# A change to a kernel

A Trainium2 kernel in raw Bass. Each change is traced through the code before it is run; then its result is given, and at the end why.

## The inputs

From the reference program:

~~~python
D_MODEL = 2048
BATCH = 1
SEQ = 512
DEPTH = 1
N_MIXERS = 4
N_SWA = (DEPTH + 3) // N_MIXERS
N_RWKV = (DEPTH + 2) // N_MIXERS
N_MLSTM = (DEPTH + 1) // N_MIXERS
N_FOX = DEPTH // N_MIXERS
SWA_HEAD_DIM = 64
SWA_HEADS = D_MODEL // SWA_HEAD_DIM
SWA_KV_HEADS = SWA_HEADS // 8
SWA_GROUP = SWA_HEADS // SWA_KV_HEADS
SWA_WIDTH = SWA_HEADS * SWA_HEAD_DIM
SWA_KV_WIDTH = SWA_KV_HEADS * SWA_HEAD_DIM
SWA_IN = 2 * SWA_WIDTH + 2 * SWA_KV_WIDTH
SWA_WINDOW = 128
SWA_BLOCK = 128
REL_BUCKETS = 32
REL_MAX_DIST = 128
RWKV_HEAD_DIM = 64
RWKV_HEADS = D_MODEL // RWKV_HEAD_DIM
RWKV_DECAY_LORA = 96
RWKV_AAA_LORA = 96
RWKV_N_MIX = 6
MLSTM_HEADS = 8
MLSTM_V_DIM = D_MODEL // MLSTM_HEADS
MLSTM_QK_DIM = MLSTM_V_DIM // 2
MLSTM_QK_WIDTH = MLSTM_HEADS * MLSTM_QK_DIM
MLSTM_V_WIDTH = MLSTM_HEADS * MLSTM_V_DIM
MLSTM_IN = 2 * MLSTM_QK_WIDTH + 3 * MLSTM_V_WIDTH + 2 * MLSTM_HEADS
MLSTM_CHUNK = 128
FOX_HEAD_DIM = 64
FOX_HEADS = D_MODEL // FOX_HEAD_DIM
FOX_BLOCK = 128
def setup_inputs(seed=0):
    out = dict(first_inputs(seed))
    for name, value in second_inputs(seed + 1).items():
        if name != "x":
            out[name + "_2"] = value
    return out
def setup_inputs(seed=0):
    import zlib
    import numpy as np
    out = dict(_drawn_inputs(seed))
    spreads = {}
    factors = {'swa_norm': 4.766,
     'swa_q_gain': 8.0,
     'swa_k_gain': 8.0,
     'swa_sinks': 8.0,
     'attn_norm_w_2': 4.489,
     'diff_subln_w_2': 7.967,
     'mla_q_norm_w_2': 8.0,
     'mla_kv_norm_w_2': 8.0,
     'final_norm_w_2': 2.865}
    for name, (base, spread) in spreads.items():
        noise = np.random.default_rng([zlib.crc32(name.encode()), seed]).standard_normal(out[name].shape)
        drawn = base * np.exp(spread * noise) if base else spread * noise
        out[name] = __import__('jax').numpy.asarray(drawn.astype(out[name].dtype))
    for name, factor in factors.items():
        out[name] = (out[name] * factor).astype(out[name].dtype)
    return out
~~~

## The kernel

This version passes the check below. Parts that the changes do not touch are left out, as marked.

~~~python
from contextlib import ExitStack
import math
import numpy as np
import concourse.bass as bass
from concourse import mybir
F32 = mybir.dt.float32
F32R = mybir.dt.float32r
ALU = mybir.AluOpType
ACT = mybir.ActivationFunctionType
AX = mybir.AxisListType
P = 128
D = 2048
S = 512
NT = S // P
KC = D // P
CW = 512
EPS = 1e-6
AHEAD = 3
WARM = 7
HD = 64
KVH = 4
GROUP = 8
SUM_QUARTERS = {4: (1, 0), 5: (1, 1), 6: (1, 2), 8: (1, 3), 12: (1, 7), 13: (1, 8), 20: (1, 11), 23: (1, 14),
                25: (2, 0), 26: (2, 1), 27: (2, 2), 28: (2, 3), 36: (2, 7), 37: (2, 8), 40: (2, 11), 43: (2, 14)}
SKEW = 32
# ... lines 26 to 33 stand in the diff
KEYS = S + META
HEADS = 8
QKD = 64
# ... lines 37 to 53 left out
NTH = {"out1": 0, "k": 1, "v": 2, "out2": 3}
# ... lines 55 to 57 left out
for slot, of in enumerate((("k", 0), ("out1", 0), ("k", 1), ("k", 2), ("out1", 1), ("out1", 2), ("out1", 3), ("k", 3),
                           *(("v", i) for i in range(4)), *(("out2", i) for i in range(4)))):
    SUM_SLOT[of] = slot
SIGNED_AT, META_UNITS = 4 * KC + 1, 104
# ... lines 62 to 68 left out
def alibi_distance():
    q = np.arange(P)[:, None]
    tiles = []
    for j in range(NT):
        rel = P * j + q - np.arange((j + 1) * P)[None, :]
# ... lines 74 to 88 left out
def t5_onehot():
# ... lines 90 to 94 left out
    marks = np.zeros((33, BIAS_W), np.float32)
    marks[bucket[inside], np.nonzero(inside)[0]] = 1.0
    marks[32, ~inside] = 1.0
    return marks
def build(nc, a, out):
    with ExitStack() as ctx:
# ... lines 101 to 111 left out
        def over(name, shape, offset, dt=F32):
            return place(name, shape, dt, offset)[0]
        def sem(name):
            return ctx.enter_context(nc.semaphore(name))
        setA_hi, SETA = place("setA_hi", [P, KC, S], F32R)
        setA_lo = sb("setA_lo", [P, KC, S], F32R)
# ... lines 118 to 123 stand in the diff
        kT_hi = over("kT_hi", [P, S], B_HI + 24576, F32R)
        k_twice = over("k_twice", [P, NT, 2, HD], B_HI + 26624)
        kT_lo = over("kT_lo", [P, S], B_HI + 26624, F32R)
        sm = over("sm", [P, 2, 2, 256], B_HI + 28672)
        w_raw = sb("w_raw", [P, 2, 4, CW])
        w_hi = sb("w_hi", [P, 4, CW], F32R)
        w_lo = sb("w_lo", [P, 4, CW], F32R)
        stage, STAGE = place("stage", [P, NT, CW])
        work, WORK = place("work", [P, NT, CW])
        x_in = over("x_in", [P, NT, CW], WORK)
# ... lines 134 to 145 stand in the diff
        r_x = sb("r_x", [P, NT])
        ss_q = sb("ss_q", [P, 32])
        r_q = sb("r_q", [P, 32])
# ... lines 149 to 157 left out
        gain_2 = sb("gain_2", [P, KC])
        kn, MISC = place("kn", [P, NT, KVH, HD])
        v_nat = sb("v_nat", [P, NT, KVH, HD])
# ... lines 161 to 166 stand in the diff
        xr = over("xr", [P, 2, NT, CW], MISC)
        sm2 = over("sm2", [P, 2, KEYS], MISC)
        p2 = over("p2", [P, 2, 2, KEYS], MISC + 4224)
# ... lines 170 to 201 left out
        metaT = sb("metaT", [P, META_UNITS, META], F32R)
# ... lines 203 to 216 left out
        meta_f = over("meta_f", [P, KC, META], MISC + 16384)
# ... lines 218 to 261 left out
        acc = [ctx.enter_context(nc.psum_tensor(f"acc{t}", [P, CW], F32)) for t in range(NT)]
        sc2 = ctx.enter_context(nc.psum_tensor("sc2", [P, 2 * CW], F32))
        sc = [sc2[:, 0:CW], sc2[:, CW:2 * CW]]
        turn = [ctx.enter_context(nc.psum_tensor(f"turn{t}", [P, CW], F32)) for t in range(2)]
        o_ps = turn[1]
        turn_pair, sc_pair = [turn[0][:], turn[1][:]], sc
# ... lines 268 to 270 left out
        qa_d = nc.dram_tensor("qa_d", (S, HEADS * VD), F32).ap()
        qb_d = nc.dram_tensor("qb_d", (S, HEADS * QB), F32).ap()
        kvb_d = nc.dram_tensor("kvb_d", (KEYS, D), F32).ap()
# ... lines 274 to 286 stand in the diff
        s_bias = sem("s_bias")
        s_var, s_root = sem("s_var"), sem("s_root")
        s_qsq, s_qvar, s_qsqrt = sem("s_qsq"), sem("s_qvar"), sem("s_qsqrt")
# ... lines 290 to 294 left out
        s_tr, s_pT, s_pv, s_o = sem("s_tr"), sem("s_pT"), sem("s_pv"), sem("s_o")
        s_silu, s_og = sem("s_silu"), sem("s_og")
        s_xin, s_x1, s_x1d, s_x1back = sem("s_xin"), sem("s_x1"), sem("s_x1d"), sem("s_x1back")
# ... lines 298 to 304 stand in the diff
        s_st, s_gld, s_zero = sem("s_st"), sem("s_gld"), sem("s_zero")
        s_lam, s_alibi, s_fin_w, s_x1in, s_h2, s_fin = (sem("s_" + n) for n in ("lam", "alibi", "fin_w", "x1in", "h2", "fin"))
        s_qp_hi = sem("s_qp_hi")
# ... lines 308 to 313 left out
        s_block, s_sum2, s_sum3, s_sum4 = (sem(f"s_{n}") for n in ("block", "sum2", "sum3", "sum4"))
# ... lines 315 to 317 left out
        s_lastacc, s_p1, s_x1pair, s_comb = sem("s_lastacc"), sem("s_p1"), sem("s_x1pair"), sem("s_comb")
        class Attend:
            def __init__(self, kind):
# ... lines 321 to 324 left out
                self.ld_qk = [sem(f"s_{kind}_ld_qk{i}") for i in range(2)]
                self.ld_v = [sem(f"s_{kind}_ld_v{i}") for i in range(2)]
                self.full, self.free, self.score, self.m, self.p, self.pv, self.o, self.pT, self.pTm = (
                    sem(f"s_{kind}_{n}") for n in ("full", "free", "score", "m", "p", "pv", "o", "pT", "pTm"))
# ... lines 329 to 338 left out
        x2 = a["x"]
# ... lines 340 to 343 left out
        lows, raws, tiles = [0, 0], [0, 0], [0] * 8
        single = set()
        def load(which, n, singly=False):
# ... lines 347 to 379 left out
        F_LAST = B[35]
# ... lines 381 to 392 left out
        def wait_low(eng, f):
            if kind[f] == SPLIT:
                eng.wait_ge(s_lo, 8 + number[f] + 1)
            elif kind[f] == SUMMED:
                eng.wait_ge(s_wlo, number[f] + 1)
            else:
                eng.wait_ge(s_lastlo, number[f] + 1)
        def w_at(f):
            n = f - F_LAST
            if n < 0 or EARLY_WL <= n < EARLY_WL + 4:
                return w_hi[:, f % 4], w_lo[:, f % 4]
            if n < EARLY_WL:
                return wl_hi[:, n], wl_lo[:, n]
            return we_hi[:, n - 12], we_lo[:, n - 12]
# ... lines 407 to 431 left out
        def stage_of(m, cols=CW):
# ... lines 433 to 442 left out
        def _(sp):
            w_in = a["swa_w_in"].rearrange("(q k p) c -> p q k c", p=P, k=4)
            w_out = a["swa_w_out"].rearrange("(q k p) c -> p q k c", p=P, k=4)
            w_out2 = a["w_out"].rearrange("(q k p) c -> p q k c", p=P, k=4)
            def small(dst, src):
                sp.dma_start(dst, src).then_inc(s_small, 16)
            group = [0]
            def next_slot():
                g = group[0]
                group[0] += 1
                free_slot(sp, g)
                return loads[g][0]
            def load_chunk(w, col, quads=(0, 1, 2, 3)):
                for rows in quads:
                    slot = next_slot()
                    sp.dma_start(w_raw[:, slot], w[:, rows, :, col:col + CW]).then_inc(s_raw[slot], 16)
            def load_tile(f, src):
                slot, i, _ = raw_at[f]
                free_tile(sp, f)
                sp.dma_start(w_raw[:, slot, i], src).then_inc(s_tile[4 * slot + i], 16)
            def load_pair(c, w):
                rows, col = w.rearrange("(k p) c -> k p c", p=P), PAIR_COL[c]
                w_a, w_b = rows[:, :, col:col + CW], rows[:, :, col + CW:col + 2 * CW]
                def sums_there(m):
                    if m % 2 == 0:
                        sp.wait_ge(s_sum2, 32 * (SUM_SLOT[c, m // 2] + 1))
                        sp.wait_ge(s_sum4, 16 * (SUM_SLOT[c, m // 2] + 1))
# ... lines 470 to 488 left out
                for m in range(8):
                    load_tile(B[c] + FIRST + 3 * m, w_a[H2[c][m]])
                    load_tile(B[c] + FIRST + 3 * m + 1, sum_d[c][m, :, 3])
                    load_tile(B[c] + FIRST + 3 * m + 2, w_b[H2[c][m]])
                    if c == "out2" and m >= 4:
# ... lines 494 to 511 stand in the diff
            small(gain_qk[:, 0], a["swa_q_gain"].partition_broadcast(P))
            small(gain_qk[:, 1], a["swa_k_gain"].partition_broadcast(P))
            for i in range(4):
                load_chunk(w_in, i * CW)
            for i in range(4):
                load_chunk(w_in, i * CW + 2560)
            small(gain_2[:], a["attn_norm_w"])
            load_chunk(w_out, 0)
# ... lines 520 to 523 left out
            load_chunk(w_out, 3 * CW, quads=(1, 2, 3))
            for dst, name in ((gain_cq, "mla_q_norm_w"), (gain_ckv, "mla_kv_norm_w"), (cos, "cos"), (sin, "sin"),
                              (cos_m, "cos_m"), (sin_m, "sin_m"), (slopes, "slopes")):
                sp.dma_start(dst[:] if name not in ("cos", "sin") else dst[:].rearrange("p t d -> p (t d)"),
                             a[name]).then_inc(s_small2, 16)
            sp.dma_start(subln[:], a["diff_subln_w"].partition_broadcast(P)).then_inc(s_small2, 16)
            sp.wait_ge(s_row_d, 16)
            sp.dma_start(mask[:], a["mask"]).then_inc(s_small2, 16)
# ... lines 532 to 541 left out
            for j in range(1, 3):
                slot = next_slot()
                sp.dma_start(w_raw[:, slot], w_uq[:, :, j * CW:(j + 1) * CW]).then_inc(s_raw[slot], 16)
            for j in range(2):
                slot = next_slot()
                sp.dma_start(w_raw[:, slot, 0:2], w_ukv[:, :, 2 * j * CW:(2 * j + 1) * CW]).then_inc(s_raw[slot], 16)
                sp.dma_start(w_raw[:, slot, 2:4], w_ukv[:, :, (2 * j + 1) * CW:(2 * j + 2) * CW]).then_inc(s_raw_2nd[j], 16)
# ... lines 549 to 557 left out
            for t in range(NT):
                rows = out[t * P:(t + 1) * P, :].rearrange("p (c w) -> p c w", c=4)
                first = 0 if t < NT - 1 else 2
                sp.wait_ge(s_fin, 2 * t + 1)
                sp.dma_start(rows[:, first:3], h2[:, first:3, t]).then_inc(s_out, 16)
                sp.wait_ge(s_fin, 2 * t + 2)
                sp.dma_start(rows[:, 3], h2_last[:, t]).then_inc(s_out, 16)
            sp.wait_ge(s_out, 16 * (2 * NT + 1))
        @block.tensor
        def _(pe):
            mm = nc.tensor.matmul
            def project(c, k, t, hi, lo, cols=CW, K=KC, kc=None):
# ... lines 570 to 572 left out
                if k == 0 and c == 12:
                    if t >= 2:
                        pe.wait_ge(s_dif, t - 1)
                    else:
                        pe.wait_ge(s_comb, t + 5)
                elif k == 0 and c == 19:
                    if t < 2:
                        pe.wait_ge(s_comb, 8 * NTH["v"] + 7 + t)
                    elif t == 2:
                        pe.wait_ge(s_mevac, 4)
                elif k == 0:
                    pe.wait_ge(s_evac, 4 * E[c] + (t + 2) % 4 + 1 if c == 13 else 4 * E[c] + t + 1)
                rows = slice(t * P, (t + 1) * P)
                kc = k if kc is None else kc
                wh, wl = (w[:, 0:cols] for w in w_at(n))
# ... lines 588 to 594 left out
            def project_meta(m, k, lhs, cols=CW, K=KC, slot=None):
# ... lines 596 to 598 left out
                mm(dst, lhs, w_hi[:, slot, 0:cols], start=(k == 0), stop=False)
                last = mm(dst, lhs, w_lo[:, slot, 0:cols], start=False, stop=(k == K - 1))
                if k == K - 1:
                    last.then_inc(s_meta, 1)
            def turn4(b, bank, tiles):
                pe.wait_ge(s_turn_lo, b + 1)
                for t, tile in enumerate(tiles):
                    last = nc.tensor.transpose(turn[bank][:, t * P:(t + 1) * P], tile, ident[:])
# ... lines 607 to 612 stand in the diff
            pe.sem_inc(DIFF.pv, EARLY)
            pe.wait_ge(s_ident, 2)
# ... lines 615 to 635 stand in the diff
                for t in range(NT):
                    project(0, k, t, setA_hi, setA_lo)
            pe.wait_ge(s_rel, 1)
            pe.wait_ge(s_small, 80)
            mm(sc[0][0:32, 0:BIAS_W], rel[:], marks[:], start=True, stop=True).then_inc(s_row_ps, 1)
            for k in range(KC):
                for t in range(NT):
                    project(1, k, t, setA_hi, setA_lo)
# ... lines 644 to 653 left out
            def scores(g, u):
# ... lines 655 to 657 left out
                pe.wait_ge(s_m, g * UNITS + u + EARLY)
# ... lines 659 to 719 left out
            def product(c, p, i, hi, lo, dst, start, stop):
                wh, wl = w_at(B[c] + p)
# ... lines 722 to 728 left out
            def project_pair(c, straight):
                n, h1, h2 = NTH[c], H1[c], H2[c]
                pe.wait_ge(s_s, 2 * SUM_AT[c] + 4)
                for m in range(8):
                    for j in range(4):
                        p = 4 * m + j
                        wait_low(pe, B[c] + p)
                        for i in range(2):
# ... lines 737 to 741 left out
                            elif j == 2:
                                if m == 0:
                                    pe.wait_ge(s_evac, 4 * E[straight] + 4 + i + 1)
                                product(c, p, i, sx_hi[:, 0, m, top], sx_lo[:, 0, m, top], acc[i][:], m == 0, m == 7)
                            else:
                                if m == 0:
                                    pe.wait_ge(s_evac, 4 * E[straight] + 4 + 2 + i + 1)
                                product(c, p, i, setB_hi[:, h2[m], low], setB_lo[:, h2[m], low], acc[2 + i][:], m == 0, m == 7)
                for m in range(8):
                    for j in range(3):
                        p = FIRST + 3 * m + j
                        wait_low(pe, B[c] + p)
                        for i in range(2):
# ... lines 755 to 761 left out
                            else:
                                if m == 0:
                                    pe.wait_ge(s_w, 2 * n + i + 1)
                                product(c, p, i, sy_hi[:, 1, m, top], sy_lo[:, 1, m, top], acc[i][:], m == 0, m == 7)
            project_pair("out1", 9)
            def x1_turn(b, signal, count, src):
                if b % 4 == 0:
                    pe.wait_ge(signal, count)
                f = b % 4
                turn4(b, f % 2, [src[:, t, f * P:(f + 1) * P] for t in range(NT)])
            for k in range(KC):
                if k == 4:
                    pe.wait_ge(s_comb, 2)
                if 4 <= k < 8:
                    x1_turn(32 + k - 4, s_x1, 2, xr[:, 0])
                if 8 <= k < 12:
                    x1_turn(36 + k - 8, s_x1, 3, xr[:, 1])
                if k >= 12:
# ... lines 780 to 792 stand in the diff
                if 4 <= k < 8:
                    x1_turn(44 + k - 4, s_x1, 4, stage)
                if k == 8:
                    pe.wait_ge(s_turn_lo, 44 + EARLY)
                if k >= 12:
                    pe.wait_ge(s_turn_lo, 44 + (k - 12) + 1 + EARLY)
                kc = X1_ORDER[k]
                for t in range(NT):
                    if t == NT - 1:
                        project_meta(0, k, meta_window(4 * kc + 1), 320)
                    project(13, k, t, setA_hi, setA_lo, 320, kc=kc)
            for k in range(KC):
                for t in range(NT):
                    project(14, k, t, setA_hi, setA_lo)
# ... lines 807 to 813 left out
            def meta_product(c, p, unit, start, stop):
                wh, wl = w_at(B[c] + p)
# ... lines 816 to 819 left out
            def project_mid(c):
                n, h1, h2, (X0, X1) = NTH[c], H1[c], H2[c], banks_of[c]
                for m in range(8):
                    for j in range(3):
                        p = 3 * m + j
                        wait_low(pe, B[c] + p)
                        for i in range(2):
                            top = slice(i * P, (i + 1) * P)
                            if j == 0:
                                if m == 0 and c == "k":
                                    pe.wait_ge(s_turn_lo, 48 + EARLY)
                                elif m == 0:
                                    pe.wait_ge(s_comb, 8 * NTH["k"] + 5 + i)
                                product(c, p, i, setA_hi[:, h1[m], top], setA_lo[:, h1[m], top], X0[i], m == 0, m == 7)
                                if i == 0:
                                    if m == 0 and c == "k":
                                        pe.wait_ge(s_evac, 4 * E[14] + 4 + 3)
# ... lines 837 to 839 left out
                            elif j == 1:
                                if m == 0 and c == "k":
                                    pe.wait_ge(s_s, 2 * SUM_AT["x"] + 8)
                                    pe.wait_ge(s_evac, 4 * E[14] + 4 + i + 1)
                                elif m == 0:
                                    pe.wait_ge(s_comb, 8 * NTH["k"] + 7 + i)
# ... lines 846 to 1078 left out
            def project_last(n, t):
# ... lines 1080 to 1087 left out
                wh, wl = w_at(F_LAST + n)
# ... lines 1089 to 1100 left out
        def _(act):
            def make_hi(f):
# ... lines 1103 to 1105 left out
                else:
# ... lines 1107 to 1109 left out
                    elif i == 0:
                        act.wait_ge(s_raw[slot], target)
# ... lines 1112 to 1118 left out
                nc.scalar.activation(w_at(f)[0], raw_of(f), ACT.Copy).then_inc(done, 1)
            def split_hi(c, k):
                make_hi(B[c] + k + AHEAD)
            def evacuate(c, scale, end=None, cols=CW, dst=stage):
                end = B[c] + KC if end is None else end
                for n, t in enumerate((2, 3, 0, 1) if c == 12 else range(NT)):
# ... lines 1125 to 1128 left out
                    nc.scalar.activation(dst[:, t, 0:cols], acc[t][:, 0:cols], ACT.Copy,
                                         scale=scale[:, t:t + 1] if scale is not None else 1.0).then_inc(s_evac, 1)
            def evacuate_meta(m, cols=CW):
# ... lines 1132 to 1135 left out
                nc.scalar.activation(sum_of(m)[:, 0:cols], bank[32:32 + rows, 0:cols], ACT.Copy).then_inc(s_mtmp, 1)
# ... lines 1137 to 1144 left out
            def store(c, dst, col, m=None, src=stage, signal=s_st):
                cols = slice(col, col + CW)
                act.wait_ge(s_evac, 4 * E[c] + 8)
                act.dma_start(dst[0:S, :].rearrange("(t p) c -> p t c", p=P)[:, :, cols], src[:]).then_inc(signal, 16)
                if m is not None:
                    store_meta(m, dst, col)
            def turn_hi(b, bank, dst, gain):
                act.wait_ge(s_turned, b + 1)
                nc.scalar.activation(dst, turn[bank][:], ACT.Copy, scale=gain).then_inc(s_turn_hi, 1)
            act.dma_start(w_raw[:, 0, 0], a["swa_w_in"][0:P, 2048:2048 + CW]).then_inc(s_w0, 16)
            act.dma_start(gain_in[:], a["swa_norm"]).then_inc(s_gain_in, 16)
            act.sem_inc(s_evac, 4)
            act.sem_inc(MLA.free, 1)
            act.sem_inc(DIFF.free, 1)
            act.wait_ge(s_ident, 2)
# ... lines 1160 to 1173 stand in the diff
            act.wait_ge(s_row_ps, 1)
            nc.scalar.activation(bias_row[:], sc[0][0:32, 0:BIAS_W], ACT.Copy).then_inc(s_row, 1)
            act.wait_ge(s_row, 1)
            act.dma_start(row_d, bias_row[:].unsqueeze(1).to_broadcast([32, SKEW + 1, BIAS_W])).then_inc(s_row_d, 16)
# ... lines 1178 to 1181 left out
            def weigh(g, u):
                act.wait_ge(s_m, g * UNITS + u + 1 + EARLY)
                act.wait_ge(s_tr, g * UNITS + u + 1)
                first = P if u % NT == 0 else 0
                for h in range(2):
                    nc.scalar.activation(p_w[:, u % 2, h, first:], sm[:, u % 2, h, first:], ACT.Exp,
                                         bias=negm[:, u % 2, h:h + 1], scale=-1.0, accum_out=den[:, u % 2, h:h + 1])
                nc.scalar.activation(sink_e[:, u % 2], sink_d[:, u % 2], ACT.Exp).then_inc(s_p, 1)
            def keep_pT(g, u):
                act.wait_ge(s_tr, g * UNITS + u + 1 + EARLY)
                act.wait_ge(s_pv, g * UNITS + u + 1)
                nc.scalar.activation(pT[:, u % 2].rearrange("p a q -> p (a q)"), turn[0][:], ACT.Copy).then_inc(s_pT, 1)
            def keep_qT(g, b):
                act.wait_ge(s_qturn, g * 5 + b + 1)
                if b == 0:
                    nc.scalar.activation(kT_hi[:], turn[1][:], ACT.Copy).then_inc(s_qhi, 1)
# ... lines 1198 to 1202 left out
            for g in range(4):
                for H in range(32):
# ... lines 1205 to 1219 left out
                    if H == 0:
                        act.wait_ge(s_evac, 4 * E[g + 1] + 8)
# ... lines 1222 to 1229 left out
            def gate_sigmoid(g):
                act.wait_ge(s_evac, 4 * E[g + 5] + 8)
# ... lines 1232 to 1243 left out
            def load_xr(j, t):
                cols, tiles = slice((j + 1) * CW, (j + 2) * CW), slice(t, t + 1)
# ... lines 1246 to 1254 left out
            def split_s(c, b):
# ... lines 1256 to 1258 left out
                nc.scalar.activation(x_hi[:, :, pairs], sf[:, 0:2], ACT.Copy).then_inc(s_shi, 1)
                nc.scalar.activation(y_hi[:, :, pairs], sf[:, 2:4], ACT.Copy).then_inc(s_shi, 1)
            def begin_pair(c, straight, scale=None):
                for t in range(NT):
# ... lines 1263 to 1267 left out
                    nc.scalar.activation(stage[:, t], acc[t][:], ACT.Copy,
                                         scale=scale[:, t:t + 1] if scale is not None else 1.0).then_inc(s_evac, 1)
            def keep_p1(c):
                bank, last = (banks_of[c][0], 21) if c in banks_of else (turn_pair, FIRST - 4)
                for i in range(2):
# ... lines 1273 to 1276 left out
                    nc.scalar.activation(parts_of[c][0][:, i], bank[i], ACT.Copy).then_inc(s_p1, 1)
            def scale_part(c, part, i):
                signal, n = ((s_comb, 8 * NTH[c] + 1 + i), (s_dif, 2 * NTH[c] + 1 + i),
                             (s_comb, 8 * NTH[c] + 7 + i), (s_comb, 8 * NTH[c] + 3 + i))[part]
                t, rows = i + (2 if part in (1, 3) else 0), parts_of[c][part][:, i]
                act.wait_ge(signal, n)
                nc.scalar.activation(rows, rows, ACT.Copy, scale=r_2[:, t:t + 1]).then_inc(s_scaled, 1)
            def store_half(n, src, col, signal):
                act.wait_ge(s_scaled, n)
                act.dma_start(kv_d[0:S, :].rearrange("(t p) c -> p t c", p=P)[:, :, col:col + CW], src[:]).then_inc(signal, 16)
# ... lines 1287 to 1300 left out
            for p in range(AHEAD + 1, PAIR + AHEAD):
                make_hi(B["out1"] + p)
                if p in (18, 20, 22, 24):
                    t = (p - 18) // 2
                    store_x1(0, 1, stage[:], slice(t, t + 1))
# ... lines 1306 to 1309 left out
                    act.wait_ge(s_x1d, 64)
                    act.wait_ge(s_x1sq, 4)
                    keep_p1("out1")
# ... lines 1313 to 1318 stand in the diff
                    store_x1(1, 2, xr[:, 0])
                    for t in range(NT):
# ... lines 1321 to 1337 left out
                if k == 12:
                    act.wait_ge(s_metaF, 1)
                    for n, sign in enumerate((1.0, -1.0)):
                        nc.scalar.activation(metaT[:, SIGNED_AT + n:SIGNED_AT + 32:4], meta_f[:, 0:8], ACT.Copy, scale=sign)
                    nc.scalar.activation(metaT[:, 1:4 * KC:4], meta_f[:], ACT.Copy).then_inc(s_metaH, 1)
# ... lines 1343 to 1360 left out
            for k in range(KC):
# ... lines 1362 to 1367 left out
                if k == 7:
                    act.wait_ge(s_kpe_ps, 1)
                    for f in range(2):
                        last = nc.scalar.activation(ckvmT[:, f, 0:META], sc[0][:, (f + 1) * META:(f + 2) * META], ACT.Copy,
                                                    scale=gain_ckv[:, f:f + 1])
# ... lines 1373 to 1573 left out
            def load_x1_tile(c, t):
                cols, tiles = slice(c * CW, (c + 1) * CW), slice(t, t + 1)
# ... lines 1576 to 1802 left out
        def _(dve):
            V = nc.vector
            def turn_lo(b, bank, dst, hi, gain):
                dve.wait_ge(s_turn_hi, b + 1)
                V.scalar_tensor_tensor(dst, turn[bank][:], gain, hi.bitcast(F32), ALU.mult, ALU.subtract).then_inc(s_turn_lo, 1)
            dve.sem_inc(s_turn_lo, EARLY)
            dve.sem_inc(s_m, EARLY)
            dve.sem_inc(s_qT, EARLY)
            dve.sem_inc(s_o, 1)
            dve.sem_inc(s_mevac, 1)
            for A in (MLA, DIFF):
                dve.sem_inc(A.m, 1)
                dve.sem_inc(A.o, 1)
            V.memset(metaT[:].bitcast(F32), 0.0)
# ... lines 1817 to 1828 stand in the diff
            dve.wait_ge(s_small, 80)
            after(dve, V.tensor_tensor(gain_qk[:, 0], gain_qk[:, 0], gain_qk[:, 1], ALU.mult))
            after(dve, V.tensor_scalar(gain_qk[:, 0], gain_qk[:, 0], HD ** -0.5, None, ALU.mult))
            dve.wait_ge(s_evac, 8)
            k_st = stage[:, :, 0:256]
            after(dve, V.tensor_tensor(work[:, :, 0:256], k_st, k_st, ALU.mult))
            after(dve, V.tensor_reduce(ss_q[:, 0:16].rearrange("p (t h) -> p t h", t=NT),
                                       work[:, :, 0:256].rearrange("p t (h d) -> p t h d", d=HD), AX.X, ALU.add))
            V.tensor_scalar(ss_q[:, 0:16], ss_q[:, 0:16], 1.0 / HD, EPS, ALU.mult, ALU.add).then_inc(s_var, 1)
            V.tensor_copy(v_nat[:], stage[:, :, 256:512].rearrange("p t (h d) -> p t h d", d=HD)).then_inc(s_kn, 1)
            dve.wait_ge(s_root, ROOT_K)
            for t in range(NT):
                last = V.tensor_tensor(kn[:, t], stage[:, t, 0:256].rearrange("p (h d) -> p h d", d=HD),
                                       r_q[:, 4 * t:4 * t + 4].unsqueeze(2).to_broadcast([P, KVH, HD]), ALU.mult)
# ... lines 1843 to 1847 left out
            def low_qT(g, b):
                dve.wait_ge(s_qhi, g * 5 + b + 1)
                if b == 0:
                    V.tensor_tensor(kT_lo[:], turn[1][:], kT_hi[:].bitcast(F32), ALU.subtract).then_inc(s_qT, 1)
# ... lines 1852 to 1856 left out
            def soften(g, u):
# ... lines 1858 to 1868 left out
                V.tensor_tensor(sink_d[:, u % 2], negm[:, u % 2], sink_p[:, u % 2], ALU.subtract).then_inc(s_m, 1)
# ... lines 1870 to 1873 left out
            def keep_o(g, u):
                dve.wait_ge(s_pv, g * UNITS + u + 1 + EARLY)
                hp, j = u // NT, u % NT
                dst = o_nat[:, bass.ds(g, 1), j, hp * P:(hp + 1) * P].rearrange("p o (h d) -> p (o h) d", h=2)
                V.tensor_tensor(dst, o_ps[:, 0:P].rearrange("p (h d) -> p h d", h=2),
                                rden[:, u % 2].unsqueeze(2).to_broadcast([P, 2, HD]), ALU.mult).then_inc(s_o, 1)
# ... lines 1880 to 1941 left out
            def split_s_lo(c, b):
                n, size, sf = 2 * (SUM_AT[c] + b), 2 if c == "x" else 4, sums_of[c]
                pairs = slice(size * b, size * (b + 1))
                x_hi, x_lo, y_hi, y_lo = (mx_hi, mx_lo, my_hi, my_lo) if c == "x" else (sx_hi, sx_lo, sy_hi, sy_lo)
# ... lines 1946 to 2011 left out
            def begin_mid(c):
# ... lines 2013 to 2015 left out
                for i in range(2):
                    product_done(c, 3, i, 23)
                    dve.wait_ge(s_p1, n + i + 1)
                    V.tensor_tensor(c_d[:, i], X1[i], c_p[:, i], ALU.subtract).then_inc(s_v, 1)
                group_lo(c, 26)
                for i in range(2):
                    dve.wait_ge(s_v, n + i + 1)
                    product_done(c, 2, i, 22)
                    V.tensor_tensor(c_w[:, i], acc[i][:], c_d[:, i], ALU.add).then_inc(s_w, 1)
            def end_mid(c, turn=None):
                n, (c_p, c_d, c_w, c_22), (X0, X1) = 8 * NTH[c], parts_of[c], banks_of[c]
                dve.wait_ge(s_w, 2 * NTH[c] + 2)
                for i in range(2):
                    product_done(c, 4, i, 45)
                    V.tensor_tensor(c_p[:, i], X0[i], c_p[:, i], ALU.add).then_inc(s_comb, 1)
                group_lo(c, 48)
                group_lo(c, 49)
                for i in range(2):
                    product_done(c, 5, i, 46)
                    V.tensor_tensor(c_22[:, i], X1[i], c_w[:, i], ALU.add).then_inc(s_comb, 1)
                group_lo(c, 50)
                for i in range(2):
                    V.tensor_tensor(c_d[:, i], X1[i], c_d[:, i], ALU.add).then_inc(s_comb, 1)
                    group_lo(c, 51 + i)
                for i in range(2):
                    dve.wait_ge(s_comb, n + 3 + i)
                    product_done(c, 6, i, 47)
                    V.tensor_tensor(c_w[:, i], acc[i][:], c_w[:, i], ALU.add).then_inc(s_comb, 1)
# ... lines 2044 to 2046 left out
            def last_mid(c):
                c_d, X0 = parts_of[c][1], banks_of[c][0]
                dve.wait_ge(s_comb, 8 * NTH[c] + 8)
                for i in range(2):
                    product_done(c, 7, i, 55)
                    V.tensor_tensor(c_d[:, i], X0[i], c_d[:, i], ALU.subtract).then_inc(s_dif, 1)
# ... lines 2053 to 2062 left out
            for m in range(8):
                for j in range(4):
                    group_lo("out1", 4 * m + j)
                if m == 3:
                    dve.wait_ge(s_evac, 4 * E[9] + 8)
# ... lines 2068 to 2071 left out
            for p in range(FIRST + 4, PAIR):
                group_lo("out1", p)
            end_second("out1")
# ... lines 2075 to 2081 stand in the diff
                turn_lo(b, b % 2, setA_lo[:, kc], setA_hi[:, kc], gain_2[:, kc:kc + 1])
# ... lines 2083 to 2090 stand in the diff
            x1_wholes(0)
            x1_differences(0, 0)
            dve.wait_ge(s_metaH, 1)
            top_hi = metaT[:, 1:4 * 8:4].bitcast(F32)
            V.tensor_tensor(metaT[:, SIGNED_AT + 2:SIGNED_AT + 32:4], meta_f[:, 0:8], top_hi, ALU.subtract)
            V.tensor_tensor(metaT[:, SIGNED_AT + 3:SIGNED_AT + 32:4], top_hi, meta_f[:, 0:8], ALU.subtract)
            V.tensor_tensor(metaT[:, 3:4 * KC:4], meta_f[:], metaT[:, 1:4 * KC:4].bitcast(F32), ALU.subtract).then_inc(s_metaT, 1)
# ... lines 2098 to 2101 left out
            dve.wait_ge(s_evac, 4 * E[12] + 8)
# ... lines 2103 to 2106 left out
            dve.wait_ge(s_metaT, 1)
# ... lines 2108 to 2114 left out
            dve.wait_ge(s_turn_lo, 48 + EARLY)
# ... lines 2116 to 2141 left out
            dve.wait_ge(s_evac, 4 * E[13] + 8)
# ... lines 2143 to 2361 left out
            for m in range(8):
                for j in range(4):
                    group_lo("out2", 4 * m + j)
                if m == 3:
                    dve.wait_ge(s_evac, 4 * E[32] + 8)
# ... lines 2367 to 2403 left out
_INS = ["x", "rel_bias", "swa_norm", "swa_w_in", "swa_q_gain", "swa_k_gain", "swa_sinks", "swa_w_out", "meta_tokens_2",
        "attn_norm_w_2", "w_in_2", "diff_lambda_2", "diff_subln_w_2", "mla_q_norm_w_2", "w_uq_2", "mla_kv_norm_w_2",
        "w_ukv_2", "w_out_2", "final_norm_w_2"]
def kernel(**inputs):
    import numpy as _np
# ... lines 2409 to 2413 left out
    def give(name, v):
        arrays[f"in_{name}"] = v
        args[name] = nc.dram_tensor(f"in_{name}", v.shape, _mybir.dt.float32, kind="ExternalInput").ap()
    for name in _INS:
        v = _np.ascontiguousarray(inputs[name])
# ... lines 2419 to 2424 stand in the diff
    give("mask", causal_mask())
    give("alibi", alibi_distance())
    give("slopes", _np.tile(_np.exp2(-8.0 * _np.arange(1, HEADS + 1) / HEADS).astype(_np.float32), (P, 1)))
# ... lines 2428 to 2430 left out
    return r.results[0]["out0"].reshape(1, S, D)
~~~

## The check

Each version is built for the chip and then run in the instruction-level simulator with its race detector on. The run must end, and the outputs must be finite and agree with the reference within bounds. A version can fail by a data race, a semaphore race, a deadlock, NaN or inf, wrong values, a read of memory that it has not written, or a refusal by the build. The simulator fills memory that was never written with NaN and refuses most reads of bytes that still belong to an earlier tile.

## Change 1, to the kernel above

~~~diff
--- before.py
+++ after.py
@@ -26,8 +26,9 @@
 BIAS_W = 384
 BANNED = -1e30
 UNITS = (GROUP // 2) * NT
-X_AT = [0, 128, 256, 512, 1024, 1536, 2048]
-X_SUMS = [7, 9, 11, 13]
+X_AT = [0, 1, 2, 4, 8, 16]
+X_SUMS = [8, 10, 12, 14]
+HI_FIRST = 3
 EARLY = 2
 BANK_CUT = 272
 META = 16
@@ -118,6 +119,7 @@
         setB_hi, B_HI = place("setB_hi", [P, KC, S], F32R)
         setB_lo, B_LO = place("setB_lo", [P, KC, S], F32R)
         x_nat = over("x_nat", [P, NT, D], B_HI)
+        x_t = over("x_t", [P, KC, S], B_LO)
         o_nat = over("o_nat", [P, 4, NT, CW], B_LO)
         bias = over("bias", [P, GROUP, 256], B_HI)
         qT_a = over("qT_a", [P, GROUP // 2, S], B_HI + 16384, F32R)
@@ -134,12 +136,8 @@
         qT_b = over("qT_b", [P, GROUP // 2, S], WORK, F32R)
         ident = sb("ident", [P, P])
         gain_in = sb("gain_in", [P, KC])
-        gain_qk = over("gain_qk", [P, 2, HD], B_LO + 4096)
         sinks = sb("sinks", [P, KVH * GROUP])
         sink_g = sb("sink_g", [P, GROUP])
-        rel = over("rel", [33, KVH * GROUP], B_LO + 5120)
-        marks = over("marks", [33, BIAS_W], B_LO)
-        bias_row = over("bias_row", [KVH * GROUP, BIAS_W], B_LO + 2048)
         half = sb("half", [P, 32])
         warmed = sb("warmed", [P, 1])
         ss_x = sb("ss_x", [P, NT])
@@ -161,6 +159,10 @@
         vg = sb("vg", [P, NT, HD])
         p_w, P_W = place("p_w", [P, 2, 2, 256])
         pT = sb("pT", [P, 2, 4, P])
+        gain_qk = over("gain_qk", [P, 2, HD], P_W + 4096)
+        rel = over("rel", [33, KVH * GROUP], P_W + 5120)
+        marks = over("marks", [33, BIAS_W], P_W)
+        bias_row = over("bias_row", [KVH * GROUP, BIAS_W], P_W + 2048)
         mask, MASK = place("mask", [P, KEYS])
         meta_nat = over("meta_nat", [2 * META, D], SETA + 24576)
         meta_sq = over("meta_sq", [2 * META, D], SETA + 57344)
@@ -274,13 +276,14 @@
         gate_d = nc.dram_tensor("gate_d", (S, CW), F32).ap()
         sum_d = {c: nc.dram_tensor(f"sum_{c}", (8, P, 4, CW), F32).ap() for c in NTH}
         row_d = nc.dram_tensor("row_d", (KVH * GROUP, SKEW + 1, BIAS_W), F32).ap()
-        s_w0, s_gain_in = sem("s_w0"), sem("s_gain_in")
+        s_w0, s_w1, s_gain_in = sem("s_w0"), sem("s_w1"), sem("s_gain_in")
         s_raw = [sem(f"s_raw{i}") for i in range(2)]
         s_raw_2nd = [sem(f"s_raw_2nd{i}") for i in range(2)]
         s_hi, s_lo, s_used = sem("s_hi"), sem("s_lo"), sem("s_used")
         s_acc, s_evac = sem("s_acc"), sem("s_evac")
         s_turned, s_turn_hi, s_turn_lo = sem("s_turned"), sem("s_turn_hi"), sem("s_turn_lo")
-        s_x = [sem(f"s_x_in{j}") for j in range(len(X_AT) - 1)]
+        s_x = sem("s_x_in")
+        s_xt = [sem(f"s_xt_in{j}") for j in range(len(X_AT) - 1)]
         s_small, s_ident = sem("s_small"), sem("s_ident")
         s_half, s_rel = sem("s_half"), sem("s_rel")
         s_row_ps, s_row, s_row_d = sem("s_row_ps"), sem("s_row"), sem("s_row_d")
@@ -298,7 +301,7 @@
         s_xr = [sem(f"s_xr{j}") for j in range(2)]
         s_x1sq = sem("s_x1sq")
         s_small2, s_out = sem("s_small2"), sem("s_out")
-        s_meta_in, s_mturn, s_metaF, s_metaH, s_metaT = (sem("s_" + n) for n in ("meta_in", "mturn", "metaF", "metaH", "metaT"))
+        s_meta_in, s_metaF, s_metaH, s_metaT = (sem("s_" + n) for n in ("meta_in", "metaF", "metaH", "metaT"))
         s_meta, s_mtmp, s_mevac, s_mstage, s_mst = (sem("s_" + n) for n in ("meta", "mtmp", "mevac", "mstage", "mst"))
         s_kpe, s_kpe_ps, s_kpeT, s_ckvm = sem("s_kpe"), sem("s_kpe_ps"), sem("s_kpeT"), sem("s_ckvm")
         s_short = [sem(f"s_short{i}") for i in range(2)]
@@ -494,18 +497,26 @@
                         q = 2 * (m - 4)
                         sp.wait_ge(s_used, B[c] + FIRST + 4)
                         sp.dma_start(wl_raw[:, q:q + 2], w_out2[:, ORDER[q] // 4, q % 4:q % 4 + 2, 3 * CW:D]).then_inc(s_wl[m - 4], 16)
-            def load_x(j):
-                cols = slice(X_AT[j], X_AT[j + 1])
-                sp.dma_start(x_nat[:, :, cols], x2.rearrange("(t p) c -> p t c", p=P)[:, :, cols]).then_inc(s_x[j], 16)
+            def load_xt(j):
+                tiles = slice(X_AT[j], X_AT[j + 1])
+                sp.dma_start(x_t[:, tiles], a["x_t"].rearrange("(k p) s -> p k s", p=P)[:, tiles]).then_inc(s_xt[j], 16)
+            def load_x(t):
+                sp.dma_start(x_nat[:, t], x2[t * P:(t + 1) * P]).then_inc(s_x, 16)
+            load_xt(0)
+            next_slot()
+            sp.dma_start(w_raw[:, 0, 1], w_in[:, 0, 1, 2048:2048 + CW]).then_inc(s_w1, 16)
+            load_xt(1)
+            sp.dma_start(w_raw[:, 0, 2:4], w_in[:, 0, 2:4, 2048:2048 + CW]).then_inc(s_raw[0], 16)
+            load_xt(2)
+            load_xt(3)
+            load_chunk(w_in, 2048, quads=(1,))
+            load_xt(4)
+            load_chunk(w_in, 2048, quads=(2,))
             load_x(0)
             load_x(1)
-            sp.dma_start(w_raw[:, next_slot(), 1:4], w_in[:, 0, 1:4, 2048:2048 + CW]).then_inc(s_raw[0], 16)
+            load_chunk(w_in, 2048, quads=(3,))
             load_x(2)
             load_x(3)
-            load_chunk(w_in, 2048, quads=(1,))
-            load_x(4)
-            load_x(5)
-            load_chunk(w_in, 2048, quads=(2, 3))
             small(rel[0:32, :], a["rel_bias"])
             small(marks[:], a["t5_marks"])
             small(sinks[:], a["swa_sinks"].partition_broadcast(P))
@@ -607,6 +618,7 @@
                 last.then_inc(s_turned, 1)
                 return last
             pe.sem_inc(s_used, 4)
+            pe.sem_inc(s_turned, KC)
             pe.sem_inc(s_tr, EARLY)
             pe.sem_inc(s_pv, EARLY)
             pe.sem_inc(MLA.pv, EARLY)
@@ -615,21 +627,20 @@
             for n in range(WARM):
                 mm(sc[1][:, 0:P], ident[:], ident[:], start=True, stop=True)
             for k in range(KC):
-                for b in ([0, 1] if k == 0 else [k + 1] if k + 1 < KC else []):
-                    if b * P in X_AT:
-                        pe.wait_ge(s_x[X_AT.index(b * P)], 16)
-                    turn4(b, b % 2, [x_nat[:, t, b * P:(b + 1) * P] for t in range(NT)])
-                if k == 0:
-                    pe.wait_ge(s_turn_hi, 1)
-                    wait_low(pe, 0)
-                    wh, wl = w_at(0)
+                if k < HI_FIRST:
+                    wh, wl = w_at(k)
+                    pe.wait_ge(s_hi, k + 1)
+                    pe.wait_ge(s_turn_hi, k + 1)
                     for t in range(NT):
-                        pe.wait_ge(s_evac, t + 1)
-                        mm(acc[t][:], setA_hi[:, 0, t * P:(t + 1) * P], wh, start=True, stop=False)
-                        mm(acc[t][:], setA_hi[:, 0, t * P:(t + 1) * P], wl, start=False, stop=False)
-                    pe.wait_ge(s_turn_lo, 1 + EARLY)
+                        if k == 0:
+                            pe.wait_ge(s_evac, t + 1)
+                        mm(acc[t][:], setA_hi[:, k, t * P:(t + 1) * P], wh, start=(k == 0), stop=False)
+                    pe.wait_ge(s_turn_lo, k + 1 + EARLY)
                     for t in range(NT):
-                        last = mm(acc[t][:], setA_lo[:, 0, t * P:(t + 1) * P], wh, start=False, stop=False)
+                        mm(acc[t][:], setA_lo[:, k, t * P:(t + 1) * P], wh, start=False, stop=False)
+                    wait_low(pe, k)
+                    for t in range(NT):
+                        last = mm(acc[t][:], setA_hi[:, k, t * P:(t + 1) * P], wl, start=False, stop=False)
                     last.then_inc(s_used, 1)
                     continue
                 pe.wait_ge(s_turn_lo, k + 1 + EARLY)
@@ -780,13 +791,6 @@
                     x1_turn(40 + k - 12, s_x1back, 16, stage)
                 for t in (2, 3, 0, 1):
                     project(12, k, t, setB_hi, setB_lo)
-                if k == 9:
-                    pe.wait_ge(s_meta_in, 32)
-                    pe.wait_ge(s_comb, 8)
-                    for f in range(KC):
-                        last = nc.tensor.transpose(sc[1][:, f * META:(f + 1) * META], meta_nat[0:META, f * P:(f + 1) * P],
-                                                   ident[0:META, 0:META])
-                    last.then_inc(s_mturn, 1)
             pe.wait_ge(s_turn_lo, 40 + EARLY)
             pe.wait_ge(s_metaT, 1)
             for k in range(KC):
@@ -1160,14 +1164,21 @@
             nc.scalar.activation(warmed[:], ident[:, 0:1], ACT.Copy)
             act.wait_ge(s_w0, 16)
             nc.scalar.activation(w_hi[:, 0], w_raw[:, 0, 0], ACT.Copy).then_inc(s_hi, 1)
+            def x_hi(k):
+                if k in X_AT:
+                    act.wait_ge(s_xt[X_AT.index(k)], 16)
+                nc.scalar.activation(setA_hi[:, k], x_t[:, k], ACT.Copy, scale=gain_in[:, k:k + 1]).then_inc(s_turn_hi, 1)
             act.wait_ge(s_gain_in, 16)
-            turn_hi(0, 0, setA_hi[:, 0], gain_in[:, 0:1])
+            x_hi(0)
+            act.wait_ge(s_w1, 16)
+            nc.scalar.activation(w_hi[:, 1], w_raw[:, 0, 1], ACT.Copy).then_inc(s_hi, 1)
+            x_hi(1)
             act.wait_ge(s_raw[0], 16)
-            for f in range(1, AHEAD):
-                nc.scalar.activation(w_hi[:, f], w_raw[:, 0, f], ACT.Copy).then_inc(s_hi, 1)
+            nc.scalar.activation(w_hi[:, 2], w_raw[:, 0, 2], ACT.Copy).then_inc(s_hi, 1)
+            x_hi(2)
             for k in range(KC):
-                if k + 1 < KC:
-                    turn_hi(k + 1, (k + 1) % 2, setA_hi[:, k + 1], gain_in[:, k + 1:k + 2])
+                if k + AHEAD < KC:
+                    x_hi(k + AHEAD)
                 split_hi(0, k)
             act.wait_ge(s_root, ROOT_X)
             evacuate(0, r_x)
@@ -1313,6 +1324,7 @@
                 if p == FIRST + 20:
                     for n in range(2):
                         act.dma_start(meta_nat[n * META:(n + 1) * META], a["meta_tokens"]).then_inc(s_meta_in, 16)
+                    act.dma_start(meta_f[:].rearrange("p k m -> p (k m)"), a["meta_t"]).then_inc(s_meta_in, 16)
             for k in range(KC):
                 split_hi(12, k)
                 if k == 2:
@@ -1817,12 +1829,13 @@
             V.memset(ss_kv[:], 1.0)
             V.memset(rel[32:33, :], BANNED).then_inc(s_rel, 1)
             for b in range(KC):
-                turn_lo(b, b % 2, setA_lo[:, b], setA_hi[:, b], gain_in[:, b:b + 1])
+                dve.wait_ge(s_turn_hi, b + 1)
+                V.scalar_tensor_tensor(setA_lo[:, b], x_t[:, b], gain_in[:, b:b + 1], setA_hi[:, b].bitcast(F32),
+                                       ALU.mult, ALU.subtract).then_inc(s_turn_lo, 1)
                 if b in X_SUMS:
-                    if b == X_SUMS[0]:
-                        for signal in s_x:
-                            dve.wait_ge(signal, 16)
                     t = X_SUMS.index(b)
+                    if t == 0:
+                        dve.wait_ge(s_x, 64)
                     after(dve, V.tensor_tensor_reduce(work[:].rearrange("p t c -> p (t c)"), x_nat[:, t], x_nat[:, t], 1.0, 0.0,
                                                       ALU.mult, ALU.add, ss_x[:, t:t + 1]))
             V.tensor_scalar(ss_x[:], ss_x[:], 1.0 / D, EPS, ALU.mult, ALU.add).then_inc(s_var, 1)
@@ -2075,7 +2088,7 @@
             for j in range(2):
                 dve.wait_ge(s_xr[j], 64)
                 V.tensor_tensor(xr[:, j], xr[:, j], (stage, work)[j][:], ALU.add).then_inc(s_x1, 1)
-            dve.wait_ge(s_meta_in, 32)
+            dve.wait_ge(s_meta_in, 48)
             after(dve, V.tensor_tensor_reduce(meta_sq[:], meta_nat[:], meta_nat[:], 1.0, 0.0, ALU.mult, ALU.add, ss_m[:]))
             V.tensor_scalar(ss_m[:], ss_m[:], 1.0 / D, EPS, ALU.mult, ALU.add).then_inc(s_var, 1)
             def x1_lo(b, kc):
@@ -2083,8 +2096,7 @@
             dve.wait_ge(s_small, 96)
             for f in range(8):
                 x1_lo(32 + f, 4 + f)
-            dve.wait_ge(s_mturn, 1)
-            V.tensor_tensor(meta_f[:], sc[1][:, 0:KC * META].rearrange("p (k m) -> p k m", k=KC),
+            V.tensor_tensor(meta_f[:], meta_f[:],
                             gain_2[:].unsqueeze(2).to_broadcast([P, KC, META]), ALU.mult).then_inc(s_metaF, 1)
             dve.wait_ge(s_turn_lo, 40 + EARLY)
             dve.wait_ge(s_x1d, 96)
@@ -2419,6 +2431,8 @@
         name = name.removesuffix("_2")
         v = v[0] if v.shape[0] == 1 else v
         give(name, _np.ascontiguousarray(v.reshape(-1, P).T) if name in _BY_PARTITION else v)
+    give("x_t", _np.ascontiguousarray(_np.asarray(inputs["x"])[0].T))
+    give("meta_t", _np.ascontiguousarray(_np.asarray(inputs["meta_tokens_2"]).reshape(META, KC, P).transpose(2, 1, 0).reshape(P, -1)))
     give("t5_marks", t5_onehot())
     for name, v in zip(("cos", "cos_m", "sin", "sin_m"), rotations()):
         give(name, v)
~~~

### Trace

1. Hunks in order.
   - Constants: `X_AT` becomes tile indices, `X_SUMS` shifts by one, `HI_FIRST = 3`.
   - Buffers: `x_t` over B_LO. `gain_qk`, `rel`, `marks` and `bias_row` move from B_LO to P_W.
   - Semaphores: adds `s_w1` and five `s_xt`, reduces six `s_x` to one, drops `s_mturn`.
   - SP: new load order for x_t, w_raw and x_nat.
   - PE: `s_turned` is credited 16, the input transposes go, k = 0..2 are written out. The metadata transposes into `sc[1]` go, with waits `s_meta_in` 32 and `s_comb` 8.
   - ACT: `x_hi` reads x_t, plus a third DMA on `s_meta_in` into meta_f.
   - DVE: low halves from x_t, `s_x` 64, `s_meta_in` 48, in-place meta_f multiply.
   - Host: `x_t` and `meta_t`.

2. Extents. x_t is 16 * 512 * 4 = 32768 bytes, equal to setB_lo. p_w is 2*2*256*4 = 4096 bytes and pT, the next placement, is 4096. marks takes P_W+0..1536, bias_row 2048..3584, gain_qk 4096..4608, rel 5120..5248. None overlap, and all lie within p_w and pT. Nothing new is allocated in SBUF.

3. Semaphore count: before, s_w0, s_gain_in, six s_x and s_mturn make 9. After, s_w0, s_w1, s_gain_in, s_x and five s_xt make 9. No growth.

4. Does the data match? `x_t` in DRAM is [D, S], viewed as "(k p) s -> p k s", so x_t[p, k, s] = x[s, 128k+p]. The removed transpose of `x_nat[:, t, b*P:(b+1)*P]` gave column t*128+q for the same element. Same values. `meta_t` is reshape(META,KC,P).transpose(2,1,0), so meta_f[p,k,m] = meta[m,128k+p], as the old transposes gave.

5. Load coverage. load_xt covers 0:1, 1:2, 2:4, 4:8, 8:16. In `x_hi(k)` the waits fall at k = 0,1,2,4,8 on s_xt[0..4]; tile 3 rides on s_xt[2] and tile 15 on s_xt[4]. Each semaphore gets one increment of 16, so no wait can be met by a partial transfer. The last, index 5 (value 16), is never asked for.

6. Weight tiles of group 0: tile 0 by s_w0 on ACT's queue, tile 1 by s_w1, tiles 2 and 3 by one DMA on s_raw[0]. ACT waits s_w0, s_w1, s_raw[0] before reading tiles 0, 1, 2; tile 3 is read by make_hi(3) afterwards. s_raw[0] still gets 16 for this group. The low half needs w_hi of the same tile, so its writer must follow s_hi, which carries the DMA order; its code is left out. The bare `next_slot()` still counts group 0.

7. PE, k=0: s_hi 1, s_turn_hi 1, `s_evac` t+1 against the credit of 4. hi*hi starts each acc bank with start=True, then lo*hi after s_turn_lo 3, then hi*lo after wait_low(0). k=1 and k=2 use start=False and wait for s_turn_lo 4 and 5. Each bank has one group and gets all three products. Each k gives one s_used. k=3 falls to the old path, waiting for s_turn_lo 6, which DVE's b=3 gives; that follows s_turn_hi 4, so setA_hi is ordered as well.

8. Deadlock? ACT order: w0, x0, w1, x1, w2, x2, then (x3, w3), (x4, w4)... SP may block at quad 2 for group 0's slot. Releasing it needs hi and lo of tiles 0..3, whose inputs are x tiles 0..3 and raw group 0, all issued earlier. Quad 3 needs tiles 4..7. make_hi(7) comes at k=4 and may need s_used for k=3, which needs DVE b=3 only. x_hi(8) at k=5 needs load_xt(4), issued before quad 2. DVE blocks at b=8 for s_x 64; load_x(2) and load_x(3) follow quad 3, which needs nothing beyond b=3. No cycle. At b=15 ACT guards `k + AHEAD < KC`, so x_hi ends at 15.

9. `s_x` is shared by four DMAs, and the Trainium skill's DMA page warns of intermediate counts there. The only printed wait is for the total, 64, so all have landed. The sums run at b = 8,10,12,14 for t = 0..3, four in all.

10. DVE's new operands: x_t and setA_hi are SBUF, both from partition 0, so the VectorE quadrant warning does not apply. x_t's DMA and gain_in's DMA are ordered through ACT's waits and s_turn_hi. The destination setA_lo is not read there.

11. `s_turned`: PE credits 16 where transposes once gave 16. ACT's printed `turn_hi` for b >= 16 waits b+1 >= 17, so it still needs a real transpose. s_turn_hi and s_turn_lo still gain 16. The counts of the later `turn4` calls are unchanged.

12. Reuse of B_LO: o_nat is first written by DVE in keep_o. DVE itself has read x_t through b=15, after s_turn_hi 16, so ACT's reads are finished too. Closed for the printed writers.

13. Reuse of P_W: weigh(0,0) writes bytes 0..2047 over marks, weigh(0,1) writes 2048..4095 over bias_row. Could the row_d DMA still read bias_row? weigh waits for a real s_m, since the count is u+1+EARLY. The softened scores need the bias, which comes from row_d and so follows the DMA. The lines that load bias are left out. marks was read by the PE matmul before s_row_ps, for which ACT waited.

14. gain_qk in pT: the first writer is keep_pT(0,0), waiting s_tr 3 and s_pv 1. gain_qk's product is formed before `s_evac` 8 and feeds k; its final use lies in left-out lines before attention. Formerly o_nat's j=2 tile lay over B_LO+4096 and was written at keep_o(0,2), so it was dead early in group 0. A late use is not indicated: k is prepared for all four heads at once from kn, and scores of u=0 need it. rel is dead once s_row_ps fires. The rel memset is on partition 32 and its DMA on 0..31, disjoint.

15. meta_f: MISC+16384, 1024 bytes. kn 4096 + v_nat 4096 + vg 1024 + p_w 4096 + pT 4096 = 17408, so it is pT's last 1024 bytes. xr ends at 16384. The DMA is issued at p = FIRST+20 of out1, after make_hi calls which wait on PE use of out1 tiles. PE matmuls complete in program order per the Trainium skill's TensorE page, so pT reads are past. Another overlay there in left-out lines cannot be judged.

16. `s_meta_in`: three DMAs, total 48, and DVE waits for 48 before meta_nat and meta_f. gain_2 is covered by `s_small` 96. The multiply is in place over identical elements. s_metaF then frees ACT at k=12. DVE's eight x1_lo steps need only PE's k = 4..11, so no cycle.

17. PE's lost `s_comb` 8 wait protected sc[1] against DVE's reading of out1's parts. Does a later sc write now run free? project 12 writes acc only, guarded by s_dif and s_comb 5, 6. The meta products come after `pe.wait_ge(s_metaT, 1)`, and that increment is on DVE, after end_second("out1") on its FIFO queue. Ordered. No printed wait remains on s_mturn.

18. The nested name `x_hi` in ACT could clash with the one in split_s. split_s_lo shows the same names assigned locally, and split_s indexes them as a buffer, so it needs its own local assignment too. No clash follows.

19. No fault is met. The riskiest new access is the meta_f DMA into pT's tail, closed by make_hi's dependence on PE progress in out1. Next is bias_row under p_w, closed by weigh's s_m wait. The remaining doubt is hidden overlays of P_W and MISC+16384. The forecast is a pass.

Verdict before the run: it passes the check (chance of passing: 83 in 100).

### Result

The version passed the check. It also gave the right result on a Trainium2 chip.

## Why change 1 passed

A near version failed with a data race:

~~~text
RaceCondition: Single-core race (core 0)
WRITE(x_t_54) without proper synchronization with prior op WRITE(rel_74) which is DVE instruction #3, but this WRITE is only synchronized with DVE instructions through #0. The current op is SDMA packets on HWDGE queue of SP (qSPDynamicHW) engines 0,1,2,3,4,5,6,7,8,9,10,11,12,13,14,15 (#4 on engine 0).
Prior Instruction I-14933 : DVE Memset out=[dt.float32@rel_74_set+1024:[[32, 1], [1, 32]]] mode=Const constant=4048155338  update:S[s_rel]++1
[cut]
~~~

From that version to this one:

~~~diff
--- before.py
+++ after.py
@@ -137,10 +137,6 @@
         ident = sb("ident", [P, P])
         gain_in = sb("gain_in", [P, KC])
-        gain_qk = over("gain_qk", [P, 2, HD], B_LO + 4096)
         sinks = sb("sinks", [P, KVH * GROUP])
         sink_g = sb("sink_g", [P, GROUP])
-        rel = over("rel", [33, KVH * GROUP], B_LO + 5120)
-        marks = over("marks", [33, BIAS_W], B_LO)
-        bias_row = over("bias_row", [KVH * GROUP, BIAS_W], B_LO + 2048)
         half = sb("half", [P, 32])
         warmed = sb("warmed", [P, 1])
@@ -164,4 +160,8 @@
         p_w, P_W = place("p_w", [P, 2, 2, 256])
         pT = sb("pT", [P, 2, 4, P])
+        gain_qk = over("gain_qk", [P, 2, HD], P_W + 4096)
+        rel = over("rel", [33, KVH * GROUP], P_W + 5120)
+        marks = over("marks", [33, BIAS_W], P_W)
+        bias_row = over("bias_row", [KVH * GROUP, BIAS_W], P_W + 2048)
         mask, MASK = place("mask", [P, KEYS])
         meta_nat = over("meta_nat", [2 * META, D], SETA + 24576)
~~~

The easiest place to break was the new `x_t = over("x_t", [P, KC, S], B_LO)`. It takes all 32768 bytes from B_LO. In the old layout `rel` was at B_LO + 5120, 128 bytes per partition. That is inside tile 2 of x_t (bytes 4096 to 6143), which `load_xt(2)` fills. SP issues that load with no wait on DVE, while DVE runs `V.memset(rel[32:33, :], BANNED).then_inc(s_rel, 1)` on its own queue.

`rel = over("rel", [33, KVH * GROUP], P_W + 5120)` keeps this version right, with `marks`, `bias_row` and `gain_qk` moved the same way. Their later overwriters are `weigh` and `keep_pT`, which wait on s_m, s_tr and s_pv.

The near version's message names this pair: a WRITE to x_t by an SP DMA against DVE's Memset of `rel` at partition 32, I-14933. The lines that differ are exactly those four overlays. That the DMA is `load_xt(2)` follows from the offsets, since the message does not name the tile. The rule comes from the message and the code: two writes to the same bytes from different queues need an ordering, such as a semaphore, between them. `marks` (tile 0), `bias_row` (tile 1) and `gain_qk` (tile 2) also lay under x_t; races on them are not run.

The trace in hindsight. The forecast was right. Steps 1 and 2 come nearest to the deciding fact: step 1 lists x_t over B_LO and the four small buffers moving from B_LO to P_W, and step 2 sizes x_t as all of setB_lo. Neither says that at their old offsets the buffers would lie under x_t, and step 19 ranks the meta_f DMA as riskiest instead.

Step 13 is false at "weigh(0,0) writes bytes 0..2047 over marks": with `first = P` at u = 0 it writes bytes 512..1023 and 1536..2047, and only the first range is in marks. Its ordering argument stands.

Steps 6, 13 and 14 lean on left-out lines for the low halves, the bias load and the last use of gain_qk; step 17 for which out1 parts use sc[1]; step 18 infers a local name. The pass settles the overlay doubts of steps 14, 15 and 19 for the simulator's check.

To carry over. When an early DMA gains a destination laid over an existing region, list every other buffer placed at offsets in that region, including small constants set by a memset on another engine, and require either a move or an ordering, such as a semaphore, that holds the later write until the earlier buffer's writes and reads are done.
